# A change to a kernel

A Trainium2 kernel in raw Bass for eight cores. Each change is traced through the code before it is run; then its result is given, and at the end why.

## The inputs

From the reference program:

~~~python
D_MODEL = 1024
BATCH = 4
SEQ = 8192
DEPTH = 1
D_MIX = D_MODEL
D_CONV = D_MIX // 2
CONV_GROUPS = 8
CONV_GROUP_DIM = D_CONV // CONV_GROUPS
CONV_K_MIX = 3
DN_HEADS = 4
DN_HEAD_DIM = (D_MIX - D_CONV) // DN_HEADS
DN_QK = DN_HEADS * DN_HEAD_DIM
DN_V = DN_HEADS * DN_HEAD_DIM
CONV_K_QKV = 4
CHUNK = 64
FFN_HIDDEN = ((8 * D_MODEL // 3 + 255) // 256) * 256
N_MOD = 6
EPS = 1e-6
P_IN = 3 * D_CONV + 2 * DN_QK + 2 * DN_V + 2 * DN_HEADS
def setup_inputs(seed: int = 0) -> dict:
    key = jax.random.key(seed)
    ks = jax.random.split(key, 20)
    f32 = jnp.float32
    L, D = DEPTH, D_MODEL
    def normal(k, shape, scale):
        return jax.random.normal(k, shape, f32) * scale
    dt = jnp.exp(jax.random.uniform(ks[12], (L, DN_HEADS), f32) * (math.log(0.1) - math.log(0.001)) + math.log(0.001))
    return {
        'x': normal(ks[0], (BATCH, SEQ, D), 1.0),
        'c': normal(ks[1], (BATCH, D), 1.0),
        'w_ada': normal(ks[2], (L, D, N_MOD * D), 0.5 * D ** -0.5),
        'b_ada': normal(ks[3], (L, N_MOD * D), 0.02),
        'w_ada_final': normal(ks[4], (D, 2 * D), 0.5 * D ** -0.5),
        'b_ada_final': normal(ks[5], (2 * D,), 0.02),
        'g_norm_mix': 1.0 + normal(ks[6], (L, D), 0.1),
        'g_norm_ffn': 1.0 + normal(ks[7], (L, D), 0.1),
        'g_norm_final': 1.0 + normal(ks[8], (D,), 0.1),
        'w_in': normal(ks[9], (L, D, P_IN), D ** -0.5),
        'conv_w_mix': normal(ks[10], (L, CONV_K_MIX, D_CONV), CONV_K_MIX ** -0.5),
        'conv_w_qkv': normal(ks[11], (L, CONV_K_QKV, 2 * DN_QK + DN_V), CONV_K_QKV ** -0.5),
        'a_log': jnp.log(jax.random.uniform(ks[13], (L, DN_HEADS), f32, minval=1.0, maxval=16.0)),
        'dt_bias': dt + jnp.log(-jnp.expm1(-dt)),
        'g_conv_out': 1.0 + normal(ks[14], (L, D_CONV), 0.1),
        'g_dn_out': 1.0 + normal(ks[15], (L, DN_HEAD_DIM), 0.1),
        'w_out': normal(ks[16], (L, D_MIX, D), D_MIX ** -0.5),
        'w_gate_up': normal(ks[17], (L, D, 2 * FFN_HIDDEN), D ** -0.5),
        'w_down': normal(ks[18], (L, FFN_HIDDEN, D), FFN_HIDDEN ** -0.5),
    }
~~~

## The kernel

This version passes the check below. Parts that the changes do not touch are left out, as marked.

~~~python
import numpy as np
from contextlib import ExitStack
import concourse.bass as bass
import concourse.mybir as mybir
from concourse.bass_utils import run_bass_kernel_spmd
F32 = mybir.dt.float32
BF = mybir.dt.bfloat16
AF = mybir.ActivationFunctionType
ALU = mybir.AluOpType
AX = mybir.AxisListType
P = 128
D = 1024
TB = 512
# ... lines 14 to 27 left out
    def tick(self, *key, by=1):
        self.n += by
        self.now[key] = self.n
        return self.sem, by
    def dma(self, *key):
        return self.tick(*key, by=16)
    def at(self, *key):
        return self.sem, (1 if self.known is None else self.known[key])
# ... lines 36 to 46 left out
    at = [((i + 0.5) / len(a), n, i) for n, a in enumerate(lists) for i in range(len(a))]
    return [lists[n][i] for _, n, i in sorted(at)]
def emit(nblk_own, nblk_pre, known, counts):
    nc = bass.Bass("TRN2", target_bir_lowering=False)
    NTOK_OWN = nblk_own * TB
    NTOK_PRE = nblk_pre * TB
# ... lines 53 to 88 left out
    with ExitStack() as es:
        evs = []
        def ev(name):
            e = Ev(nc, es, name, known)
            evs.append(e)
            return e
# ... lines 95 to 113 left out
        cwq = sb("cwq", [P, 12, 4])
# ... lines 115 to 132 left out
        h1T = sb("h1T", [P, 8, TB], BF)
        modbc = sb("modbc", [P, 2, D])
        sh_o, gs_o = modbc[:, 0, :], modbc[:, 1, :]
        arena = sb("arena", [P, 28992])
# ... lines 137 to 149 left out
        qkvp = carve(3120, BF, 12)
# ... lines 151 to 159 left out
        kT, ktok, v, M = ([carve(1024, BF), s1[:, 1024 * i:1024 * i + 1024].bitcast(BF).rearrange("p (a b) -> p a b", a=4)]
                          for i in range(4))
        qT, W, T, Q, attn = (carve(1024, BF) for _ in range(5))
        Ef = carve(1024, F32, 2)
# ... lines 164 to 174 left out
        def set_of(b):
            return 0 if b >= nblk_pre else (nblk_pre - b) % 2
        def c4(tile, c):
            return tile[:, c, :].rearrange("p (a b) -> p a b", a=4)
        def full(b):
            return b >= nblk_pre
        ada_jobs = [(w_ada_d, 0, "pp", 0), (w_ada_d, 1, "pp", 1), (w_ada_d, 2, "gate", 0), (w_ada_d, 5, "gate", 1),
                    (w_ada_d, 3, "pp", 2), (w_ada_d, 4, "pp", 3), (w_adaf_d, 0, "mod", 0), (w_adaf_d, 1, "mod", 1)]
        NADA = 16
        NFOLD = 30
        NCAST = 48
        nad = min(nblk_pre - 1, 6)
        ncb = nblk_pre - 1
        f0 = min(2, nblk_pre - 1)
        nfb = nblk_pre - f0
        ada_of = [list(range(4 + 12 * b // nad, 4 + 12 * (b + 1) // nad)) if b < nad else [] for b in range(nblk_pre)]
        cast_of = [list(range(NCAST * b // ncb, NCAST * (b + 1) // ncb)) if b < ncb else [] for b in range(nblk_pre)]
        fold_of = [list(range(NFOLD * (b - f0) // nfb, NFOLD * (b - f0 + 1) // nfb + (b == LP))) if b >= f0 else []
                   for b in range(nblk_pre)]
        const_in, cmb_in, sel_in, wab_in, kw_in, vw_in = (
            ev(n) for n in ("const_in", "cmb_in", "sel_in", "wab_in", "kw_in", "vw_in"))
        stA_in, stB_in, brow_in, gfin_in = (ev(n) for n in ("stA_in", "stB_in", "brow_in", "gfin_in"))
        fold_in = [ev("fold0_in"), ev("fold1_in")]
        fold_out = [ev("fold0_out"), ev("fold1_out")]
        cast_a, cast_g = ev("cast_a"), ev("cast_g")
        xin_in = [ev("xin%d_in" % i) for i in range(4)]
        x_out = [ev("x%d_out" % i) for i in range(NT)]
        ring_in = [ev("ring%d_in" % i) for i in range(NSLOT)]
        setup_dve, setup_pool, setup_act, crep_dve, fold_pool, bc_mm, bc_dve = (
            ev(n) for n in ("setup_dve", "setup_pool", "setup_act", "crep_dve", "fold_pool", "bc_mm", "bc_dve"))
        ssx_act, rx_pool, xs_dve, xT_mm, hT_act, hT_dve = (
            ev(n) for n in ("ssx_act", "rx_pool", "xs_dve", "xT_mm", "hT_act", "hT_dve"))
# ... lines 207 to 212 stand in the diff
        Q0_dve, y_mm, t_mm, q_mm, W_dve, T_dve, Q_act, Qf_dve = (
            ev(n) for n in ("Q0_dve", "y_mm", "t_mm", "q_mm", "W_dve", "T_dve", "Q_act", "Qf_dve"))
        m_out, m_in, lane_dve, lane_out, T_in, T0_pool = (
            ev(n) for n in ("m_out", "m_in", "lane_dve", "lane_out", "T_in", "T0_pool"))
        p_mm, R_dve, v_mm, vs_dve, vn_act, ds_mm, Sd_pool, S_dve, Sb_act = (
            ev(n) for n in ("p_mm", "R_dve", "v_mm", "vs_dve", "vn_act", "ds_mm", "Sd_pool", "S_dve", "Sb_act"))
        o_mm, osq_act, os_dve, or_pool, on_dve, ot_mm, ot_act = (
            ev(n) for n in ("o_mm", "osq_act", "os_dve", "or_pool", "on_dve", "ot_mm", "ot_act"))
        h_mm, h_act, c_mm, u_dve, uh_pool, cm_mm, cm_act, gb_mm, ya_dve, ysq_act, ys_dve, yr_pool, yn_pool = (
            ev(n) for n in ("h_mm", "h_act", "c_mm", "u_dve", "uh_pool", "cm_mm", "cm_act", "gb_mm", "ya_dve", "ysq_act",
                            "ys_dve", "yr_pool", "yn_pool"))
        z_mm, z_act, op_mm, x1_dve = (ev(n) for n in ("z_mm", "z_act", "op_mm", "x1_dve"))
        fg_mm, fu_mm, fs_act, fa_dve, fd_mm, x2_dve = (
            ev(n) for n in ("fg_mm", "fu_mm", "fs_act", "fa_dve", "fd_mm", "x2_dve"))
        fin_act, fr_pool, fin_dve, fin_pool = (ev(n) for n in ("fin_act", "fr_pool", "fin_dve", "fin_pool"))
        def win_src(g):
            return win_bf[:, g * 512:(g + 1) * 512].rearrange("(k p) c -> p k c", p=P), 8, 512
        def wgu_src(g, up):
            wd = min(512, HID - g * 512)
            c0 = (HID if up else 0) + g * 512
            return wgu_bf[:, c0:c0 + wd].rearrange("(k p) c -> p k c", p=P), 8, wd
        def wdn_src(hf, G):
            n = min(8, NHC - G * 8)
            r0 = G * 8 * P
            return wdn_bf[r0:r0 + n * P, hf * 512:(hf + 1) * 512].rearrange("(k p) c -> p k c", p=P), n, 512
        plan = []
        slot_of = {}
        def load(key, src, cast, last):
# ... lines 241 to 281 left out
        def chunk_steps(b, skew):
            seq = [("base", b)] + [(s, b, lvl) for lvl in range(4, 7) for s in ("merge_y", "merge_t")]
            seq += [("st_p", b), ("st_v", b)] + ([("st_o", b)] if full(b) else []) + [("st_s", b)]
# ... lines 285 to 293 left out
        def prep_steps(b):
            out = [("conv_k", b, 1, h) for h in range(4)]
            out += [("conv_v", b, c) for c in range(NT)]
            if full(b):
# ... lines 298 to 301 left out
            for c in range(NT):
                dec += [("decay", b, c)]
                if full(b):
# ... lines 305 to 317 left out
        def proj_kv(b):
            out = [("halo_in", b)] + [("proj", b, 1, h) for h in range(4)] + [("proj", b, 2, h) for h in range(4)] + [("ab", b)]
            if full(b) or b == LP:
                out += [("proj", b, 0, h) for h in range(4)]
            return out + [("halo_out", b)]
        def proj_rest(b):
            out = [("z_gate", b, c) for c in range(NT)] if full(b) else []
# ... lines 325 to 327 left out
            if full(b):
# ... lines 329 to 334 left out
        def order():
# ... lines 336 to 340 left out
            for b in range(NB):
                nxt_n, nxt_T = norm_steps(b + 1, 0) if b + 1 < NB else ([], [])
                prep, dec = prep_steps(b)
                if not full(b):
# ... lines 345 to 380 left out
        def col4(b, c, at):
            return scx[set_of(b)][:, at + 4 * c:at + 4 * c + 4]
# ... lines 383 to 386 left out
        def psk(key):
            return ps[bank_of[key]]
        def pbk(key):
            return psb[bank_of[key]]
        def pe_program(pe):
# ... lines 392 to 427 left out
            def project(t, wt, j, hT, c0=0):
                n = TB - c0
                for kc in range(8):
                    mm = pe.matmul(t[:, 0:n], lhsT=wt[:, kc, j * P:(j + 1) * P], rhs=hT[:, kc, c0:TB], start=(kc == 0),
                                   stop=(kc == 7))
                return mm
            def project_tok(t, wt, c):
                for kc in range(8):
                    mm = pe.matmul(t[:], lhsT=h1T[:, kc, c * P:(c + 1) * P], rhs=wt[:, kc, :], start=(kc == 0), stop=(kc == 7))
                return mm
            def proj(b, t, h):
                if h == 0:
                    if full(b) or t == 0:
                        pe.wait_ge(*rin(("pj", b, t)))
                    elif b == 0:
                        pe.wait_ge(*(kw_in if t == 1 else vw_in).at())
                    if t == 1:
                        wait_hT(b, 0)
                wt = rtile(("pj", b, t)) if full(b) or t == 0 else ring[t - 1]
                bank = take("d", ("pj", b, t, h), (pj_act if h % 2 == 0 else pj_dve).at(b, t, h))
                project(bank, wt, h, h1T, 0 if full(b) or t else TB - P).then_inc(*pj_mm.tick(b, t, h))
            def ab(b):
                t = take("d", ("ab", b), scd.at(b, "xb"))
                if b == 0:
                    pe.wait_ge(*wab_in.at())
                for tt in range(NT):
                    for kc in range(8):
                        mm = pe.matmul(t[:, tt * 8:(tt + 1) * 8], lhsT=h1T[:, kc, tt * P:(tt + 1) * P], rhs=wab[:, kc, :],
# ... lines 456 to 461 stand in the diff
                    pe.wait_ge(*setup_dve.at("diag"))
                    pe.wait_ge(*halo_pool.at(b, "in"))
                    pe.wait_ge(*pj_act.at(b, t, 2))
                    pe.wait_ge(*pj_dve.at(b, t, 3))
                cc = t * 4 + h
                for tap in range(4):
                    mm = pe.matmul(bank[:], lhsT=diagq[:, cc, tap, :], rhs=qkvp[:, cc, 5 + tap:5 + tap + TB],
                                   start=(tap == 0), stop=(tap == 3))
                mm.then_inc(*ck_mm.tick(b, t, h))
            def conv_v(b, c):
                bank = take("n", ("cv", b, c), v_act.at(b, c))
                if c == 0:
                    pe.wait_ge(*pj_act.at(b, 2, 2))
                    pe.wait_ge(*pj_dve.at(b, 2, 3))
                for h in range(4):
                    for tap in range(4):
                        mm = pe.matmul(hs(bank, h), lhsT=qkvp[:, 8 + h, 5 + tap + c * P:5 + tap + (c + 1) * P],
                                       rhs=diagq[:, 8 + h, tap, :], start=(tap == 0), stop=(tap == 3))
                mm.then_inc(*cv_mm.tick(b, c))
            def sumsq(b):
                kt_, qt_ = M[set_of(b)], attn
                bank = take("n", ("ss", b), scd.at(b, "qe") if full(b) else sca.at(b, "lk"))
                pe.wait_ge(*ksq_dve.at(b, 1, 3))
                for t in ((1, 0) if full(b) else (1,)):
                    if t == 0:
                        pe.wait_ge(*ksq_dve.at(b, 0, 3))
                    for c in range(NT):
                        for h in range(4):
                            k_ = (1 - t) * 16 + c * 4 + h
                            mm = pe.matmul(bank[:, k_:k_ + 1], lhsT=(kt_ if t else qt_)[:, h, c * P:(c + 1) * P],
                                           rhs=onesb[:, 0:1], start=True, stop=True)
                mm.then_inc(*ss_mm.tick(b))
            def k_tok(b, c):
                take("n", ("kt", b, c), kt_act.at(b, c))
                for h in range(4):
                    pe.wait_ge(*ck_act.at(b, 1, h))
                    mm = pe.transpose(out=pbk(("kt", b, c))[:, h * P:(h + 1) * P], in_=kT[set_of(b)][:, h, c * P:(c + 1) * P],
                                      identity=identb[:])
                mm.then_inc(*kt_mm.tick(b, c))
            def scal1(b):
                t = take("n", ("gc", b), scd.at(b, "gl"))
                pe.wait_ge(*scd.at(b, "g"))
                pe.matmul(t[:, 0:16], lhsT=Uf, rhs=sc[:, CG], start=True, stop=True)
                pe.matmul(t[:, 16:32], lhsT=onesf, rhs=sc[:, CG], start=True, stop=True).then_inc(*gc_mm.tick(b))
            def rows(b):
                take("n", ("rows", b), rows_dve.at(b))
                pe.wait_ge(*scd.at(b, "split"))
                for i in range(3 if full(b) else 2):
# ... lines 510 to 512 left out
            def decay(b, c):
# ... lines 514 to 521 left out
                for h in range(4):
                    kc_ = kT[set_of(b)][:, h, c * P:(c + 1) * P]
                    mm = pe.matmul(hs(t, h), lhsT=kc_, rhs=kc_, start=True, stop=True)
                mm.then_inc(*g_mm.tick(b, c))
            def attn_(b, c):
# ... lines 527 to 536 left out
                t = take("n", ("a", b, c), attn_dve.at(b, c))
                for h in range(4):
                    pe.wait_ge(*ck_act.at(b, 0, h))
                    mm = pe.matmul(hs(t, h), lhsT=kT[set_of(b)][:, h, c * P:(c + 1) * P], rhs=qT[:, h, c * P:(c + 1) * P],
                                   start=True, stop=True)
                mm.then_inc(*a_mm.tick(b, c))
            def merge_y(b, c, lvl):
# ... lines 544 to 546 left out
                for h in range(4):
                    mm = pe.matmul(hs(t, h), lhsT=c4(M[set_of(b)], c)[:, h, :], rhs=c4(T, c)[:, h, :], start=False, stop=h == 3)
# ... lines 549 to 572 left out
            def st_p(b, c):
                t = take("n", ("p", b, c), R_dve.at(b, c))
                pe.wait_ge(*state_before(b, c))
                for h in range(4):
                    mm = pe.matmul(hs(t, h), lhsT=kT[set_of(b)][:, h, c * P:(c + 1) * P], rhs=Sbf[:, h, :],
                                   start=True, stop=True)
                mm.then_inc(*p_mm.tick(b, c))
            def st_v(b, c):
                t = take("n", ("v", b, c), vn_act.at(b, c) if full(b) else vs_dve.at(b, c))
                pe.wait_ge(*R_dve.at(b, c))
                pe.wait_ge(*Qf_dve.at(b, c))
                for h in range(4):
                    mm = pe.matmul(hs(t, h), lhsT=c4(Q, c)[:, h, :], rhs=c4(v[set_of(b)], c)[:, h, :], start=True, stop=True)
                mm.then_inc(*v_mm.tick(b, c))
            def st_o(b, c):
# ... lines 588 to 590 left out
                for h in range(4):
                    pe.matmul(hs(t, h), lhsT=qT[:, h, c * P:(c + 1) * P], rhs=Sbf[:, h, :], start=True, stop=False)
                    mm = pe.matmul(hs(t, h), lhsT=c4(attn, c)[:, h, :], rhs=c4(vnew, c % 2)[:, h, :], start=False, stop=True)
                mm.then_inc(*o_mm.tick(b, c))
            def st_s(b, c):
# ... lines 596 to 598 left out
                for h in range(4):
                    mm = pe.matmul(hs(t, h), lhsT=c4(ktok[set_of(b)], c)[:, h, :], rhs=c4(vnews, c % 2)[:, h, :],
                                   start=True, stop=True)
                mm.then_inc(*ds_mm.tick(b, c))
            def proj_h(b, j):
# ... lines 604 to 606 left out
                project(t, rtile(("h", b)), j, h1T, 0 if full(b) else TB - P).then_inc(*h_mm.tick(b, j))
            def proj_c(b, j):
# ... lines 609 to 611 left out
                project(t, rtile(("c", b)), j, h1T, 0 if full(b) else TB - P).then_inc(*c_mm.tick(b, j))
            def conv_m(b, c):
# ... lines 614 to 617 left out
                for j in range(4):
                    for tap in range(3):
                        mm = pe.matmul(hs(t, j), lhsT=ucv[:, j, 6 + tap + c * P:6 + tap + (c + 1) * P], rhs=diagm[:, j, tap, :],
                                       start=(tap == 0), stop=(tap == 2))
# ... lines 622 to 663 left out
            def ffn_down(b, hf, G):
# ... lines 665 to 667 left out
                for tt in range(NT):
                    if G == 0:
                        take("d", ("fd", b, hf, tt), x2_dve.at(b, hf, tt))
                    for j in range(n):
                        J = G * 8 + j
                        mm = pe.matmul(psk(("fd", b, hf, tt))[:], lhsT=actT[:, J, tt * P:(tt + 1) * P],
# ... lines 674 to 683 left out
        def sync_program(sp):
# ... lines 685 to 703 left out
            def setup():
                for out, in_ in ((cst[:], cst_d), (cTs[:], cT_d), (prm[:, c_negA:c_negA + 4], alog_d),
                                 (prm[:, c_dtb:c_dtb + 4], dtb_d), (prm[:, c_pm:c_pm + 1], pmask_d),
                                 (prm[:, c_gmix:c_gmix + 8], gmix_d), (bpp[:], bpp_d), (gpp[:], gpp_d), (cwm[:], cwm_d),
                                 (cwq[:], cwq_d)):
# ... lines 709 to 755 left out
            def decay(b, c):
# ... lines 757 to 759 left out
                sp.dma_start(out=M_dr[b % 2][:, c * 512:(c + 1) * 512], in_=M[set_of(b)][:, c, :]).then_inc(*m_out.dma(b, c))
            def lane_in(b):
                sp.wait_ge(*m_out.at(b, 3))
                if b:
                    sp.wait_ge(*lane_dve.at(b - 1, 8, 1))
# ... lines 765 to 769 left out
            def lane_store(b):
                sp.wait_ge(*lane_dve.at(b, "out"))
# ... lines 772 to 781 left out
            def proj(b, t, h):
                if h == 0 and (full(b) or t == 0):
# ... lines 784 to 813 left out
        def pool_program(pool):
# ... lines 815 to 818 left out
            def setup():
# ... lines 820 to 832 left out
                pool.memset(qkvp[:, :, 0:8], 0.0).then_inc(*halo_pool.tick(0, "in"))
                pool.wait_ge(*const_in.at())
                for cc in range(4, 12):
                    for j in range(4):
                        if (cc + j) % 2:
                            pool.tensor_scalar(out=diagq[:, cc, j, :], in0=identf, scalar1=cwq[:, cc, j:j + 1], scalar2=0.0,
                                               op0=ALU.mult, op1=ALU.add)
                pool.memset(halo[:], 0.0).then_inc(*setup_pool.tick("diag"))
            def mod_pp(g):
                if g == 0:
                    for cc in range(4):
                        for j in range(4):
                            pool.tensor_scalar(out=diagq[:, cc, j, :], in0=identf, scalar1=cwq[:, cc, j:j + 1], scalar2=0.0,
                                               op0=ALU.mult, op1=ALU.add)
                    for jj in range(4):
                        for j in range(3):
                            op = pool.tensor_scalar(out=diagm[:, jj, j, :], in0=identf, scalar1=cwm[:, jj, j:j + 1],
                                                    scalar2=0.0, op0=ALU.mult, op1=ALU.add)
# ... lines 851 to 861 left out
                    return
                src = stB[:, (i % 2) * 1024:(i % 2) * 1024 + 1024]
                pool.wait_ge(*fold_in[i % 2].at(i))
                if i == 0:
                    pool.wait_ge(*bc_dve.at(5))
                if i == 8:
                    pool.wait_ge(*bc_dve.at(7))
                if i < 8:
                    pool.tensor_scalar(out=src, in0=src, scalar1=prm[:, c_gmix + i:c_gmix + i + 1], scalar2=None, op0=ALU.mult
                                       ).then_inc(*fold_pool.tick(i, "g"))
                    pool.wait_ge(*fold_pool.at(i, "g"))
                if i > 1:
                    pool.wait_ge(*fold_out[i % 2].at(i - 2))
                pool.tensor_tensor(out=stB[:, 2048 + (i % 2) * 512:2560 + (i % 2) * 512].bitcast(BF), in0=src,
                                   in1=gates[:, 0 if i < 8 else 1, :], op=ALU.mult).then_inc(*fold_pool.tick(i))
            def norm(b, f, tt):
                pool.wait_ge(*ssx_act.at(b, f, tt))
                r = st[:, f, 4 + tt:5 + tt]
                before = norm_before(b, f)
                if before:
                    pool.wait_ge(*xs_dve.at(*before, tt))
                pool.tensor_scalar(out=r, in0=st[:, f, tt:tt + 1], scalar1=1.0 / D, scalar2=EPS, op0=ALU.mult, op1=ALU.add
                                   ).then_inc(*rx_pool.tick(b, f, tt, 0))
                pool.wait_ge(*rx_pool.at(b, f, tt, 0))
                if b == 0 and tt == 0:
                    pool.wait_ge(*setup_pool.at("half"))
                root(r, 1, rx_pool.tick(b, f, tt))
# ... lines 889 to 895 stand in the diff
                pool.wait_ge(*halo_pool.at(b - 1, "out"))
                pool.tensor_copy(out=qkvp[:, c0:12, 5:8], in_=halo[:, c0:12, 0:3]).then_inc(*halo_pool.tick(b, "in"))
                if full(b):
                    if b > nblk_pre:
                        pool.wait_ge(*cm_mm.at(b - 1, 3))
                    pool.wait_ge(*uh_pool.at(b - 1, "out"))
                    pool.tensor_copy(out=ucv[:, :, 6:8], in_=uhalo[:]).then_inc(*uh_pool.tick(b, "in"))
            def halo_out(b):
                pool.wait_ge(*pj_act.at(b, 2, 2))
                pool.wait_ge(*pj_dve.at(b, 2, 3))
                c0 = 4
                if full(b) or b == LP:
                    pool.wait_ge(*pj_act.at(b, 0, 2))
                    pool.wait_ge(*pj_dve.at(b, 0, 3))
                    c0 = 0
                pool.wait_ge(*halo_pool.at(b, "in"))
                if b == 0:
                    pool.wait_ge(*setup_pool.at("diag"))
                if b == LP:
                    pool.tensor_scalar(out=halo[:, c0:12, 0:3], in0=qkvp[:, c0:12, TB + 5:TB + 8],
                                       scalar1=prm[:, c_pm:c_pm + 1], scalar2=None, op0=ALU.mult
                                       ).then_inc(*halo_pool.tick(b, "out"))
                else:
                    pool.tensor_copy(out=halo[:, c0:12, 0:3], in_=qkvp[:, c0:12, TB + 5:TB + 8]
                                     ).then_inc(*halo_pool.tick(b, "out"))
            def u_halo(b):
                pool.wait_ge(*u_dve.at(b, 3))
                if b == LP:
                    pool.tensor_scalar(out=uhalo[:], in0=ucv[:, :, TB + 6:TB + 8], scalar1=prm[:, c_pm:c_pm + 1],
                                       scalar2=None, op0=ALU.mult).then_inc(*uh_pool.tick(b, "out"))
                else:
                    pool.wait_ge(*uh_pool.at(b, "in"))
                    pool.tensor_copy(out=uhalo[:], in_=ucv[:, :, TB + 6:TB + 8]).then_inc(*uh_pool.tick(b, "out"))
            def gate_b(b, c):
                r = st[:, 3, c * 8:c * 8 + 8]
                pool.wait_ge(*ys_dve.at(b, c))
                pool.tensor_scalar(out=r, in0=r, scalar1=1.0 / 64, scalar2=EPS, op0=ALU.mult, op1=ALU.add
# ... lines 933 to 954 left out
            def o_norm(b, c):
# ... lines 956 to 962 left out
                pool.tensor_tensor(out=r, in0=r, in1=st[:, 5, c * 4:c * 4 + 4], op=ALU.add).then_inc(*or_pool.tick(b, c, 1))
                pool.wait_ge(*or_pool.at(b, c, 1))
                root(r, 4, or_pool.tick(b, c))
            def final(b, tt):
# ... lines 967 to 970 left out
                pool.tensor_scalar(out=r, in0=st[:, 2, tt:tt + 1], scalar1=1.0 / D, scalar2=EPS, op0=ALU.mult, op1=ALU.add
# ... lines 972 to 975 left out
                pool.tensor_tensor(out=X[:, tt, :], in0=X[:, tt, :], in1=sh_o, op=ALU.add).then_inc(*fin_pool.tick(b, tt))
# ... lines 977 to 982 left out
        def dve_program(dve):
            def setup():
# ... lines 985 to 996 left out
                for cc in range(4, 12):
                    for j in range(4):
                        if (cc + j) % 2 == 0:
                            op = dve.tensor_scalar(out=diagq[:, cc, j, :], in0=identf, scalar1=cwq[:, cc, j:j + 1], scalar2=0.0,
                                                   op0=ALU.mult, op1=ALU.add)
                op.then_inc(*setup_dve.tick("diag"))
            def ada(jid):
                _, _, kind, i = ada_jobs[jid // 2]
                half = jid % 2
                t = psk(("ada", jid))
                dve.wait_ge(*bc_mm.at(jid))
                if kind == "pp":
# ... lines 1009 to 1012 left out
                    dve.tensor_reduce(out=ppr[:, i, half * 4:half * 4 + 4], in_=tmp, axis=AX.X, op=ALU.add
# ... lines 1014 to 1017 left out
                dve.tensor_tensor(out=row, in0=t[:], in1=row, op=ALU.add).then_inc(*bc_dve.tick(jid))
                if kind == "mod" and i == 1:
                    dve.wait_ge(*bc_dve.at(jid))
                    dve.wait_ge(*gfin_in.at())
                    dve.scalar_tensor_tensor(out=row, in0=row, scalar=1.0, in1=stB[:, 3072 + half * 512:3584 + half * 512],
                                             op0=ALU.add, op1=ALU.mult).then_inc(*bc_dve.tick("gs"))
            def mod_pp(g):
                dve.wait_ge(*bc_dve.at("red", 11 if g else 3))
                dve.tensor_tensor(out=ppr[:, 2 * g:2 * g + 2, :], in0=ppr[:, 2 * g:2 * g + 2, :], in1=bpp[:, 2 * g:2 * g + 2, :],
                                  op=ALU.add).then_inc(*bc_dve.tick("sum", g))
                dve.wait_ge(*bc_dve.at("sum", g))
                cg, ch = ((c_gsm, c_shm), (c_gsf, c_shf))[g]
                dve.scalar_tensor_tensor(out=prm[:, cg:cg + 8], in0=ppr[:, 2 * g + 1, :], scalar=1.0, in1=gpp[:, g, :],
                                         op0=ALU.add, op1=ALU.mult)
# ... lines 1032 to 1037 left out
            def norm_T(b, f, kp):
# ... lines 1039 to 1042 left out
                dve.wait_ge(*xT_mm.at(b, f, kp))
                if kp == 1:
                    dve.wait_ge(*bc_dve.at("pp", f))
                for k2 in range(2):
                    kc = kp * 2 + k2
                    op = dve.tensor_scalar(out=hT[:, kc, :], in0=pbk(("xT", b, f, kp))[:, k2 * 512:(k2 + 1) * 512],
                                           scalar1=prm[:, cg + kc:cg + kc + 1], scalar2=prm[:, ch + kc:ch + kc + 1],
                                           op0=ALU.mult, op1=ALU.add)
                op.then_inc(*hT_dve.tick(b, f, kp))
            def proj(b, t, h):
                if h % 2 == 0:
                    return
                dve.wait_ge(*pj_mm.at(b, t, h))
                if b:
                    dve.wait_ge(*halo_pool.at(b - 1, "out"))
                c0 = 0 if full(b) or t else TB - P
                dve.tensor_copy(out=qkvp[:, t * 4 + h, 8 + c0:8 + TB], in_=psk(("pj", b, t, h))[:, 0:TB - c0]
                                ).then_inc(*pj_dve.tick(b, t, h))
            def ab(b):
                t = psk(("ab", b))[:, 0:32].rearrange("p (a b) -> p a b", a=4)
                dve.wait_ge(*ab_mm.at(b))
                if b:
                    dve.wait_ge(*scd.at(b - 1, "sp"))
                    dve.wait_ge(*sca.at(b - 1, "abs"))
                dve.tensor_tensor(out=sc[:, 0:16].rearrange("p (a b) -> p a b", a=4), in0=t[:, :, 0:4],
                                  in1=bch(prm[:, c_dtb:c_dtb + 4]), op=ALU.add)
                dve.tensor_scalar(out=sc[:, 16:32].rearrange("p (a b) -> p a b", a=4), in0=t[:, :, 4:8], scalar1=-1.0,
                                  scalar2=None, op0=ALU.mult).then_inc(*scd.tick(b, "xb"))
# ... lines 1071 to 1076 stand in the diff
                        dve.wait_ge(*y_mm.at(b - 1, 3, 6))
                    elif b > 1:
                        dve.wait_ge(*y_mm.at(b - 2, 3, 6))
# ... lines 1080 to 1085 stand in the diff
                    if b > nblk_pre:
                        dve.wait_ge(*or_pool.at(b - 1, 3, 1))
                    dve.tensor_scalar(out=st[:, 5, 0:16], in0=psk(("ss", b))[:, 16:32], scalar1=P * EPS,
                                      scalar2=P * EPS * EPS, op0=ALU.mult, op1=ALU.add).then_inc(*scd.tick(b, "qe"))
            def scal0(b):
                dve.wait_ge(*sca.at(b, "l"))
                if b:
                    dve.wait_ge(*scd.at(b - 1, "aM"))
                dve.scalar_tensor_tensor(out=sc[:, SPL], in0=sc[:, X32], scalar=0.0, in1=sc[:, XL], op0=ALU.max, op1=ALU.add
                                         ).then_inc(*scd.tick(b, "sp"))
                dve.wait_ge(*scd.at(b, "sp"))
                if b:
                    dve.wait_ge(*gc_mm.at(b - 1))
                else:
                    dve.wait_ge(*setup_dve.at("negA"))
                dve.tensor_tensor(out=sc[:, CG].rearrange("p (a b) -> p a b", a=4),
                                  in0=sc[:, 160:176].rearrange("p (a b) -> p a b", a=4),
                                  in1=bch(prm[:, c_negA:c_negA + 4]), op=ALU.mult).then_inc(*scd.tick(b, "g"))
            def scal1(b):
                dve.wait_ge(*gc_mm.at(b))
                if b:
                    dve.wait_ge(*scd.at(b - 1, "V"))
                dve.tensor_copy(out=sc[:, GCL], in_=psk(("gc", b))[:, 0:32]).then_inc(*scd.tick(b, "gl"))
            def scal2(b):
                gc, gl, lk = sc[:, 192:208], sc[:, 208:224], sc[:, LK]
                ex, V, R1 = sc[:, EXI], sc[:, CV], sc[:, CR]
                n = 48 if full(b) else 32
                dve.wait_ge(*scd.at(b, "gl"))
# ... lines 1114 to 1117 left out
                dve.scalar_tensor_tensor(out=ex[:, 0:16], in0=lk, scalar=-0.5, in1=gc, op0=ALU.mult, op1=ALU.add)
# ... lines 1119 to 1121 left out
                dve.scalar_tensor_tensor(out=V[:, 16:32], in0=gc, scalar=-2.0, in1=ex[:, 0:16], op0=ALU.mult, op1=ALU.add
                                         ).then_inc(*scd.tick(b, "b"))
                dve.tensor_tensor(out=V[:, 0:16], in0=ex[:, 0:16], in1=ex[:, 16:32], op=ALU.add).then_inc(*scd.tick(b, "aM"))
                if full(b):
                    dve.tensor_copy(out=V[:, 32:48], in_=gc)
                dve.wait_ge(*scd.at(b, "b"))
                dve.tensor_tensor(out=ex[:, 32:48], in0=V[:, 16:32], in1=gl, op=ALU.add).then_inc(*scd.tick(b, "V"))
# ... lines 1129 to 1145 left out
                x_ = scx[set_of(b)]
                dve.tensor_scalar(out=x_[:, 64:96], in0=x_[:, 0:32], scalar1=-1.0, scalar2=None, op0=ALU.mult
                                  ).then_inc(*scd.tick(b, "neg"))
            def rows(b):
                n = 48 if full(b) else 32
# ... lines 1151 to 1154 left out
            def decay(b, c):
                i = 0 if full(b) else c % 2
                dve.wait_ge(*g_mm.at(b, c))
                dve.wait_ge(*ef_act.at(b, c, 0))
                dve.tensor_tensor(out=M[set_of(b)][:, c, :], in0=psk(("g", b, c))[:], in1=Ef[:, i, :], op=ALU.mult
                                  ).then_inc(*M_dve.tick(b, c))
            def attn_(b, c):
                dve.wait_ge(*a_mm.at(b, c))
                dve.wait_ge(*ef_act.at(b, c, 1))
                dve.tensor_tensor(out=attn[:, c, :], in0=psk(("a", b, c))[:], in1=Ef[:, 1, :], op=ALU.mult
                                  ).then_inc(*attn_dve.tick(b, c))
                qc = qT[:, :, c * P:(c + 1) * P]
                dve.tensor_tensor(out=qc, in0=qc, in1=Erow, op=ALU.mult).then_inc(*qd_dve.tick(b, c))
            def lane(b, i):
                pr, y = Ef[:, 0, :], Ef[:, 1, 0:64]
                def at(t, off, *dims):
                    return bass.AP(t.tensor, t.offset + off, [list(t.ap[0])] + [list(d) for d in dims])
                if i == 0:
# ... lines 1173 to 1175 left out
                    if full(b):
                        dve.wait_ge(*attn_dve.at(b, 3))
                    dve.tensor_copy(out=at(lane_Z[:], 16, [34, 8]), in_=at(lane_M[:], 1, [34, 8])
                                    ).then_inc(*lane_dve.tick(b, 1, 4))
                    dve.wait_ge(*lane_dve.at(b, 1, 4))
                if i == 0:
# ... lines 1182 to 1185 left out
                    op.then_inc(*lane_dve.tick(b, 2, 1))
                    dve.wait_ge(*lane_dve.at(b, 2, 1))
                    dve.tensor_tensor(out=y[:, 0:16], in0=pr[:, 0:16], in1=pr[:, 16:32], op=ALU.add).then_inc(*lane_dve.tick(b, 2, 2))
                    dve.wait_ge(*lane_dve.at(b, 2, 2))
# ... lines 1190 to 1193 left out
                    op.then_inc(*lane_dve.tick(b, 2, 3))
                    dve.wait_ge(*lane_dve.at(b, 2, 3))
                    dve.tensor_tensor(out=at(lane_Z[:], 32, [68, 4], [16, 2], [1, 2]), in0=at(pr, 0, [4, 4], [2, 2], [1, 2]),
                                      in1=at(pr, 16, [4, 4], [2, 2], [1, 2]), op=ALU.add).then_inc(*lane_dve.tick(b, 2, 4))
                    dve.wait_ge(*lane_dve.at(b, 2, 4))
                if i in (1, 2):
# ... lines 1200 to 1205 left out
                    op.then_inc(*lane_dve.tick(b, n, 1))
                    dve.wait_ge(*lane_dve.at(b, n, 1))
                    dve.tensor_reduce(out=y[:, 0:8 * n], in_=pr.rearrange("p (x k) -> p x k", k=n)[:, 0:8 * n, :], axis=AX.X,
                                      op=ALU.add).then_inc(*lane_dve.tick(b, n, 2))
                    dve.wait_ge(*lane_dve.at(b, n, 2))
# ... lines 1211 to 1214 left out
                    op.then_inc(*lane_dve.tick(b, n, 3))
                    dve.wait_ge(*lane_dve.at(b, n, 3))
                    for p_ in range(m):
                        op = dve.tensor_reduce(out=at(lane_Z[:], p_ * 34 * n + 16 * n, [16, n], [1, n]),
                                               in_=at(pr, p_ * n ** 3, [n * n, n], [n, n], [1, n]), axis=AX.X, op=ALU.add)
                    op.then_inc(*lane_dve.tick(b, n, 4))
                    dve.wait_ge(*lane_dve.at(b, n, 4))
                if i == 3:
                    if b:
                        dve.wait_ge(*lane_out.at(b - 1))
                    dve.tensor_copy(out=lane_T[:], in_=lane_Z[:]).then_inc(*lane_dve.tick(b, "out"))
# ... lines 1226 to 1236 left out
            def merge_t(b, c, lvl):
                if lvl < 6:
                    dve.wait_ge(*t_mm.at(b, c, lvl))
                    dve.tensor_copy(out=T[:, c, :], in_=psk(("t", b, c, lvl))[:]).then_inc(*T_dve.tick(b, c, lvl))
# ... lines 1241 to 1245 left out
            def st_p(b, c):
                dve.wait_ge(*p_mm.at(b, c))
                dve.wait_ge(*v_act.at(b, c))
                vc = c4(v[set_of(b)], c)
                for h in range(4):
                    op = dve.scalar_tensor_tensor(out=vc[:, h, :], in0=hs(psk(("p", b, c)), h),
                                                  scalar=col4(b, c, NS1_)[:, h:h + 1], in1=vc[:, h, :], op0=ALU.mult, op1=ALU.add)
# ... lines 1253 to 1257 left out
            def st_s(b, c):
# ... lines 1259 to 1264 left out
                dve.tensor_tensor(out=S32, in0=Sd, in1=ps3(("s", b, c)), op=ALU.add).then_inc(*S_dve.tick(b, c))
# ... lines 1266 to 1269 left out
            def o_norm(b, c):
# ... lines 1271 to 1273 left out
                dve.tensor_reduce(out=st[:, 4, c * 4:c * 4 + 4], in_=osq, axis=AX.X, op=ALU.add).then_inc(*os_dve.tick(b, c))
                dve.wait_ge(*or_pool.at(b, c))
                dve.wait_ge(*z_act.at(b, c))
                for h in range(4):
                    op = dve.scalar_tensor_tensor(out=c4(zs, c)[:, h, :], in0=hs(psk(("o", b, c)), h),
# ... lines 1279 to 1281 left out
            def proj_c(b, j):
                dve.wait_ge(*c_mm.at(b, j))
                dve.wait_ge(*h_act.at(b, j))
                c0 = 0 if full(b) else TB - P
                h_ = hcb[:, j % 2, :] if full(b) else Erow[:, j, :]
                if b > nblk_pre:
                    dve.wait_ge(*uh_pool.at(b - 1, "out"))
                dve.tensor_tensor(out=ucv[:, j, 8 + c0:8 + TB], in0=psk(("c", b, j))[:, 0:TB - c0], in1=h_, op=ALU.mult
                                  ).then_inc(*u_dve.tick(b, j))
            def gate_b(b, c):
# ... lines 1292 to 1296 left out
                dve.tensor_tensor(out=ya[:, c % 2, :], in0=psk(("gb", b, c))[:], in1=cvt[:, c % 2, :], op=ALU.mult
# ... lines 1298 to 1301 left out
                dve.tensor_reduce(out=st[:, 3, c * 8:c * 8 + 8], in_=cvt[:, c % 2, :].rearrange("p (a b) -> p a b", a=8), axis=AX.X,
                                  op=ALU.add).then_inc(*ys_dve.tick(b, c))
            def out_proj(b, tt):
# ... lines 1305 to 1307 left out
                for hf in range(2):
                    cols = slice(hf * 512, (hf + 1) * 512)
                    dve.wait_ge(*op_mm.at(b, tt, hf))
                    dve.tensor_tensor(out=X[:, tt, cols], in0=psk(("op", b, tt, hf))[:], in1=xtile(1, tt)[:, cols], op=ALU.add
                                      ).then_inc(*x1_dve.tick(b, tt, hf))
            def ffn_up(b, J):
                dve.wait_ge(*fu_mm.at(b, J))
                dve.wait_ge(*fs_act.at(b, J))
                dve.tensor_tensor(out=actT[:, J, :], in0=psk(("fu", b, J))[:], in1=sl[:, J % 2, :], op=ALU.mult
                                  ).then_inc(*fa_dve.tick(b, J))
            def ffn_down(b, hf, G):
# ... lines 1319 to 1321 left out
                for tt in range(NT):
                    dve.wait_ge(*fd_mm.at(b, hf, G, tt))
                    dve.wait_ge(*x1_dve.at(b, tt, hf))
                    dve.tensor_tensor(out=X[:, tt, cols], in0=psk(("fd", b, hf, tt))[:], in1=X[:, tt, cols], op=ALU.add
# ... lines 1326 to 1340 left out
        def act_program(act):
# ... lines 1342 to 1357 left out
                if before:
                    act.wait_ge(*xT_mm.at(*before, 3))
                    act.wait_ge(*rx_pool.at(*before, tt))
                if f and b > nblk_pre:
                    act.wait_ge(*fin_act.at(b - 1, tt))
                act.activation(out=xsb[:, tt, :], in_=src, func=AF.Square, accum_out=st[:, f, tt:tt + 1]
                               ).then_inc(*ssx_act.tick(b, f, tt))
            def norm_T(b, f, kp):
                if kp % 2:
                    return
                cg, ch = ((c_gsm, c_shm), (c_gsf, c_shf))[f]
                hT = h2T if f else h1T
                act.wait_ge(*xT_mm.at(b, f, kp))
                if kp == 0:
                    act.wait_ge(*bc_dve.at("pp", f))
                for k2 in range(2):
                    kc = kp * 2 + k2
                    op = act.activation(out=hT[:, kc, :], in_=pbk(("xT", b, f, kp))[:, k2 * 512:(k2 + 1) * 512], func=AF.Identity,
                                        scale=prm[:, cg + kc:cg + kc + 1], bias=prm[:, ch + kc:ch + kc + 1])
                op.then_inc(*hT_act.tick(b, f, kp))
            def proj(b, t, h):
                if h % 2:
                    return
                act.wait_ge(*pj_mm.at(b, t, h))
                if b:
                    act.wait_ge(*halo_pool.at(b - 1, "out"))
                c0 = 0 if full(b) or t else TB - P
# ... lines 1385 to 1392 stand in the diff
                act.activation(out=v[set_of(b)][:, c, :], in_=psk(("cv", b, c))[:], func=AF.Silu).then_inc(*v_act.tick(b, c))
            def k_tok(b, c):
                act.wait_ge(*kt_mm.at(b, c))
                act.activation(out=ktok[set_of(b)][:, c, :], in_=pbk(("kt", b, c))[:, 0:512], func=AF.Copy
                               ).then_inc(*kt_act.tick(b, c))
            def scal0(b):
                act.wait_ge(*scd.at(b, "xb"))
                if b:
                    act.wait_ge(*scd.at(b - 1, "sp"))
                act.activation(out=sc[:, XABS], in_=sc[:, X32], func=AF.Abs).then_inc(*sca.tick(b, "abs"))
                act.wait_ge(*sca.at(b, "abs"))
                act.activation(out=sc[:, XE], in_=sc[:, XABS], func=AF.Exp, scale=-1.0).then_inc(*sca.tick(b, "e"))
                act.wait_ge(*sca.at(b, "e"))
                act.activation(out=sc[:, XL], in_=sc[:, XE], func=AF.Ln, bias=1.0).then_inc(*sca.tick(b, "l"))
            def sumsq(b):
                act.wait_ge(*ss_mm.at(b))
                if b:
                    act.wait_ge(*scd.at(b - 1, "V"))
                act.activation(out=sc[:, LK], in_=psk(("ss", b))[:, 0:16], func=AF.Ln, bias=EPS).then_inc(*sca.tick(b, "lk"))
            def scal2(b):
                act.wait_ge(*scd.at(b, "V"))
                if b > 1:
                    act.wait_ge(*scd.at(b - 2, "neg"))
                act.activation(out=scx[set_of(b)][:, 0:64], in_=sc[:, EXI], func=AF.Exp).then_inc(*sca.tick(b, "ex"))
            def decay(b, c):
                i = 0 if full(b) else c % 2
                act.wait_ge(*em_mm.at(b, c))
                k_ = c - 1 if full(b) else c - 2
                if k_ >= 0:
# ... lines 1422 to 1428 stand in the diff
                act.wait_ge(*er_mm.at(b, c))
                if c:
                    act.wait_ge(*qd_dve.at(b, c - 1))
                elif b > nblk_pre:
                    act.wait_ge(*os_dve.at(b - 1, 3))
                act.activation(out=flat(Erow), in_=psk(("er", b, c))[:], func=AF.Exp).then_inc(*er_act.tick(b, c))
                act.wait_ge(*ea_mm.at(b, c))
                if c:
                    act.wait_ge(*attn_dve.at(b, c - 1))
                act.activation(out=Ef[:, 1, :], in_=psk(("ea", b, c))[:], func=AF.Exp).then_inc(*ef_act.tick(b, c, 1))
            def merge_t(b, c, lvl):
                if lvl < 6:
                    act.wait_ge(*q_mm.at(b, c, lvl))
                    act.activation(out=Q[:, c, :], in_=psk(("q", b, c, lvl))[:], func=AF.Copy).then_inc(*Q_act.tick(b, c, lvl))
            def st_v(b, c):
                if full(b):
                    act.wait_ge(*vs_dve.at(b, c))
                    act.activation(out=vnew[:, c % 2, :], in_=psk(("v", b, c))[:], func=AF.Copy).then_inc(*vn_act.tick(b, c))
            def st_s(b, c):
                act.wait_ge(*S_dve.at(b, c))
                act.activation(out=Sbf, in_=S32, func=AF.Copy).then_inc(*Sb_act.tick(b, c))
                if b == LP and c == 3:
                    act.wait_ge(*S_dve.at("masked"))
                    act.activation(out=Sbf, in_=S32, func=AF.Copy).then_inc(*Sb_act.tick("masked"))
            def o_norm(b, c):
                act.wait_ge(*o_mm.at(b, c))
                act.wait_ge(*(os_dve.at(b, c - 1) if c else qd_dve.at(b, 3)))
                act.activation(out=flat(osq), in_=psk(("o", b, c))[:], func=AF.Square).then_inc(*osq_act.tick(b, c))
            def proj_h(b, j):
                act.wait_ge(*h_mm.at(b, j))
                if full(b):
                    if j > 1:
                        act.wait_ge(*u_dve.at(b, j - 2))
                    act.activation(out=hcb[:, j % 2, :], in_=psk(("h", b, j))[:], func=AF.Copy).then_inc(*h_act.tick(b, j))
                else:
                    if j == 0:
                        act.wait_ge(*bc_dve.at("red", 11))
                    act.activation(out=Erow[:, j, :], in_=psk(("h", b, j))[:, 0:P], func=AF.Copy).then_inc(*h_act.tick(b, j))
            def conv_m(b, c):
# ... lines 1468 to 1472 left out
                act.activation(out=cvt[:, c % 2, :], in_=psk(("cm", b, c))[:], func=AF.Copy).then_inc(*cm_act.tick(b, c))
# ... lines 1474 to 1476 left out
            def z_gate(b, c):
                act.wait_ge(*z_mm.at(b, c))
                act.activation(out=zs[:, c, :], in_=psk(("z", b, c))[:], func=AF.Silu).then_inc(*z_act.tick(b, c))
# ... lines 1480 to 1483 left out
            def ffn_up(b, J):
# ... lines 1485 to 1490 left out
                act.activation(out=sl[:, J % 2, :], in_=psk(("fg", b, J))[:], func=AF.Silu).then_inc(*fs_act.tick(b, J))
# ... lines 1492 to 1537 left out
def make_in_maps(inp, nblk_own=8, nblk_pre=8):
# ... lines 1539 to 1553 left out
    cwq = f(inp['conv_w_qkv'][0])
    cw_qkv = np.ascontiguousarray(cwq.T.reshape(12, 128, 4).transpose(1, 0, 2))
# ... lines 1556 to 1565 left out
    n_own = nblk_own * TB
    n_pre = nblk_pre * TB
# ... lines 1568 to 1570 left out
    for core in range(8):
# ... lines 1572 to 1577 left out
        m["pmask"] = np.full((P, 1), float(half), np.float32)
# ... lines 1579 to 1582 left out
def kernel(**inputs):
# ... lines 1584 to 1588 left out
    B, S_, _ = inputs['x'].shape
    out = np.empty((B, S_, D), np.float32)
    halfS = S_ // 2
    for core in range(8):
# ... lines 1593 to 1595 left out
~~~

## The check

Each version is built for the chip and then run in the instruction-level simulator with its race detector on. The run must end, and the outputs must be finite and agree with the reference within bounds. A version can fail by a data race, a semaphore race, a deadlock, NaN or inf, wrong values, a read of memory that it has not written, or a refusal by the build. The simulator fills memory that was never written with NaN and refuses most reads of bytes that still belong to an earlier tile.

## Change 1, to the kernel above

~~~diff
--- before.py
+++ after.py
@@ -207,6 +207,7 @@
         pj_mm, pj_act, pj_dve, halo_pool = (ev(n) for n in ("pj_mm", "pj_act", "pj_dve", "halo_pool"))
         ab_mm, ck_mm, ck_act, ksq_dve, ss_mm, cv_mm, v_act, kt_mm, kt_act = (
             ev(n) for n in ("ab_mm", "ck_mm", "ck_act", "ksq_dve", "ss_mm", "cv_mm", "v_act", "kt_mm", "kt_act"))
+        ck_dve = ev("ck_dve")
         sca, scd, gc_mm, rows_mm, rows_dve = (ev(n) for n in ("sc_act", "sc_dve", "gc_mm", "rows_mm", "rows_dve"))
         em_mm, ef_act, g_mm, M_dve, er_mm, er_act, ea_mm, a_mm, attn_dve, qd_dve = (
             ev(n) for n in ("em_mm", "ef_act", "g_mm", "M_dve", "er_mm", "er_act", "ea_mm", "a_mm", "attn_dve", "qd_dve"))
@@ -456,6 +457,8 @@
                                        start=(kc == 0), stop=(kc == 7))
                 mm.then_inc(*ab_mm.tick(b))
             def conv_k(b, t, h):
+                if full(b):
+                    return
                 bank = take("n", ("ck", b, t, h), ck_act.at(b, t, h))
                 if h == 0:
                     pe.wait_ge(*setup_pool.at("diag"))
@@ -889,7 +892,9 @@
             def halo_in(b):
                 if b == 0:
                     return
-                pool.wait_ge(*(ck_mm.at(b - 1, 0, 3) if full(b - 1) else cv_mm.at(b - 1, 3)))
+                if full(b - 1):
+                    pool.wait_ge(*ck_dve.at(b - 1, 0, 3, 3))
+                pool.wait_ge(*cv_mm.at(b - 1, 3))
                 if b - 2 >= nblk_pre:
                     pool.wait_ge(*fd_mm.at(b - 2, 1, 2, 3))
                 c0 = 0 if full(b) else 4
@@ -1071,6 +1076,7 @@
             def conv_k(b, t, h):
                 src = (kT[set_of(b)] if t else qT)[:, h, :]
                 dst = (M[set_of(b)] if t else attn)[:, h, :]
+                conv_taps(b, t, h)
                 dve.wait_ge(*ck_act.at(b, t, h))
                 if t and h == 0 and b:
                     if full(b) and b > nblk_pre:
@@ -1080,6 +1086,26 @@
                 if t == 0 and h == 0 and b > nblk_pre:
                     dve.wait_ge(*o_mm.at(b - 1, 3))
                 dve.tensor_tensor(out=dst, in0=src, in1=src, op=ALU.mult).then_inc(*ksq_dve.tick(b, t, h))
+            def conv_taps(b, t, h):
+                if not full(b):
+                    return
+                cc, acc = t * 4 + h, Ef[:, h % 2, :]
+                if h == 0:
+                    dve.wait_ge(*halo_pool.at(b, "in"))
+                    dve.wait_ge(*pj_act.at(b, t, 2))
+                    dve.wait_ge(*pj_dve.at(b, t, 3))
+                if t == 1 and h < 2:
+                    if b > nblk_pre:
+                        dve.wait_ge(*attn_dve.at(b - 1, 3))
+                    dve.wait_ge(*lane_dve.at(b - 1, "out"))
+                else:
+                    dve.wait_ge(*(ck_act.at(b, t, h - 2) if h > 1 else ck_act.at(b, 1, h + 2)))
+                dve.tensor_scalar(out=acc, in0=qkvp[:, cc, 5:5 + TB], scalar1=cwq[:, cc, 0:1], scalar2=None, op0=ALU.mult
+                                  ).then_inc(*ck_dve.tick(b, t, h, 0))
+                for tap in range(1, 4):
+                    dve.wait_ge(*ck_dve.at(b, t, h, tap - 1))
+                    dve.scalar_tensor_tensor(out=acc, in0=qkvp[:, cc, 5 + tap:5 + tap + TB], scalar=cwq[:, cc, tap:tap + 1],
+                                             in1=acc, op0=ALU.mult, op1=ALU.add).then_inc(*ck_dve.tick(b, t, h, tap))
             def sumsq(b):
                 if full(b):
                     dve.wait_ge(*sca.at(b, "lk"))
@@ -1385,8 +1411,9 @@
                 act.activation(out=qkvp[:, t * 4 + h, 8 + c0:8 + TB], in_=psk(("pj", b, t, h))[:, 0:TB - c0], func=AF.Copy
                                ).then_inc(*pj_act.tick(b, t, h))
             def conv_k(b, t, h):
-                act.wait_ge(*ck_mm.at(b, t, h))
-                act.activation(out=(kT[set_of(b)] if t else qT)[:, h, :], in_=psk(("ck", b, t, h))[:], func=AF.Silu
+                act.wait_ge(*(ck_dve.at(b, t, h, 3) if full(b) else ck_mm.at(b, t, h)))
+                act.activation(out=(kT[set_of(b)] if t else qT)[:, h, :], in_=Ef[:, h % 2, :] if full(b) else psk(("ck", b, t, h))[:],
+                               func=AF.Silu
                                ).then_inc(*ck_act.tick(b, t, h))
             def conv_v(b, c):
                 act.wait_ge(*cv_mm.at(b, c))
@@ -1422,7 +1449,9 @@
                     act.wait_ge(*M_dve.at(b, k_))
                 elif full(b) and b > nblk_pre:
                     act.wait_ge(*M_dve.at(b - 1, 3))
-                if b and c < (1 if full(b) else 2):
+                if full(b) and c == 0:
+                    act.wait_ge(*ck_act.at(b, 0, 3))
+                if b and not full(b) and c < 2:
                     act.wait_ge(*lane_dve.at(b - 1, "out"))
                 act.activation(out=Ef[:, i, :], in_=psk(("em", b, c))[:], func=AF.Exp).then_inc(*ef_act.tick(b, c, 0))
             def attn_(b, c):
~~~

### Trace

1. Hunks in order.
 - A new event `ck_dve`, so one more semaphore.
 - PE `conv_k` returns at once when `full(b)`. That removes its PSUM bank, its matmuls and its `h == 0` waits.
 - Pool `halo_in` now waits on `ck_dve(b-1,0,3,3)` when block b-1 is full, and always on `cv_mm(b-1,3)`.
 - DVE `conv_k` calls `conv_taps` first.
 - The new `conv_taps` reads `qkvp` and `cwq` and accumulates in `Ef[:, h % 2, :]`.
 - ACT `conv_k` takes its input from `Ef` for full blocks.
 - ACT `decay` swaps the lane wait for `ck_act(b,0,3)` in full blocks.

2. Event counts. `ck_dve` is incremented only by DVE, by 1, in program order: (b,1,0,0) to (b,1,0,3), up to (b,0,3,3). ACT waits on tap 3 and Pool on (0,3,3). `ck_mm` is now ticked only for pre blocks. The printed waits on it are ACT's pre branch and nothing else, so no printed wait names a key that never ticks.

3. Operands. `Ef = carve(1024, F32, 2)` gives 2 x 512 fp32, and `acc` is [128, 512]. `qkvp[:, cc, 5+tap:5+tap+TB]` ends at column 520 for tap 3, where `8+TB` = 520, so it is in bounds. `cwq[:, cc, tap:tap+1]` is a [P,1] fp32 scalar, which the Trainium skill allows on the Vector engine. ACT reads SBUF `Ef`, which is legal. Taps 1 to 3 each wait on `ck_dve` of the tap before, so the in-place accumulation is ordered. The arithmetic gives the same convolution, with cc = t*4+h as before.

4. Does `Ef` get overwritten early inside a block? t=1, h=0 and 1 wait for the lane end (and for `attn_dve(b-1,3)` when b > nblk_pre). t=1, h=2 waits `ck_act(b,1,0)` and h=3 waits `ck_act(b,1,1)`. t=0, h=0 waits `ck_act(b,1,2)`, h=1 waits (1,3), h=2 waits (0,0). Each slot is read by ACT before reuse. Then `decay(b,0)` has ACT wait `ck_act(b,0,3)` before writing slot 0, and slot 1 follows on the same queue. The lane wait removed there is carried through `ck_dve`, since DVE waited for `lane_dve(b-1,"out")`. Closed.

5. Can the lane wait block DVE on itself? `lane(b-1)` runs on DVE, so it must precede `conv_taps(b,1,0)` in the step list. For b > nblk_pre, the existing wait on `y_mm(b-1,3,6)` in the same step already requires the merges of b-1, and so its lane, to come earlier. For b = nblk_pre the existing wait names only b-2; the position of LP's lane is in the unprinted `order()`. It stays a possibility with no printed support.

6. Writes of `kT` and `qT` by ACT used to follow `ck_mm(b)`, hence every earlier PE reader. Is that lost? For consecutive full blocks, DVE `st_p(b-1,3)` waits `p_mm(b-1,3)`, and `S32` is updated only after `ds_mm(b-1,3)`, issued after `o_mm(b-1,3)` on PE. By the skill, matmuls complete in program order. The old order had to list those chunk steps before `conv_k(b)` for `kT` to survive, so DVE meets those waits before the taps, and `ck_dve` passes them to ACT. For the first full block `kT` set 0 last belonged to b-2. Closed on that reading.

7. Overwriting `qkvp`. ACT `proj(b+1)` follows its own `ck_act(b,0,3)`, which waited for the last tap; DVE's projections follow its own wait on `ck_act(b,0,3)`. `halo_in(b+1)` waits `ck_dve(b,0,3,3)` for the taps and `cv_mm(b,3)` for the value convolution. The write-after-read side is covered.

8. Now the waits that left with PE `conv_k`. At `h == 0` it executed `pe.wait_ge(*halo_pool.at(b, "in"))` and waits on `pj_act(b,t,2)` and `pj_dve(b,t,3)`. For full blocks none runs on PE any more. Who on PE still reads `qkvp`? `conv_v(b, c)`, with `lhsT=qkvp[:, 8 + h, 5 + tap + c * P:...]`. For c=0, tap 0 that is columns 5 to 132, and columns 5, 6, 7 are the halo.

9. Who writes those bytes? Pool: `tensor_copy(out=qkvp[:, c0:12, 5:8], in_=halo[:, c0:12, 0:3]).then_inc(*halo_pool.tick(b, "in"))`. `conv_v` at c=0 waits on `v_act`'s bank release through `take`, then `pj_act(b,2,2)` and `pj_dve(b,2,3)`. Do those projections imply the halo? ACT and DVE `proj` wait on `pj_mm(b,t,h)` and `halo_pool.at(b - 1, "out")`. That is the previous block's save, which Pool finishes before `halo_in(b)` writes. Neither waits on (b,"in"). So neither printed projection wait orders the Pool copy before the matmul.

10. Could another path supply it? DVE `conv_taps` waits `halo_pool.at(b, "in")`, but that serves DVE, and ACT through `ck_dve`. PE learns of it through `k_tok` (`ck_act(b,1,h)`) or `sumsq` (`ksq_dve(b,1,3)`). `prep_steps` lists `conv_k(b,1,0..3)` and then `conv_v(b,0..3)` before the `dec` list, so `conv_v(b,0)` can come first. Its `take` waits for the earlier user of an "n" bank, and the full block's ck banks no longer stand there. A step woven between them could release a bank through ACT or DVE after the taps; that weaving is in unprinted lines. `conv_m` may also wait on `uh_pool(b,"in")`, but its place is unprinted too.

11. The first full block, b = nblk_pre, already exposes the pair: Pool writes columns 5 to 7, PE reads them, with no printed wait between. Later full blocks repeat it. In the pre blocks PE's wait in `conv_k(b,1,0)` still precedes `conv_v`, so those stay ordered.

12. Weighing. The `Ef` reuse, the tap chain and the halo write-after-read close. The possible lane cycle rests on unprinted order. The leading fault is the value convolution's halo read, whose only printed PE wait was removed. An accidental order through woven bank releases could hide it. The forecast is an unordered Pool write and PE read of `qkvp`, reported as a data race at the first full block.

Verdict before the run: it fails with a data race (chance of passing: 30 in 100).

### Result

The version failed with a data race.

~~~text
RaceCondition: Single-core race (core 0)
READ(arena) without proper synchronization with prior op WRITE(arena) which is Pool instruction #292, but this READ is only synchronized with Pool instructions through #291.
Prior Instruction I-22190 :  PL TensorCopy out=[dt.bfloat16@arena_set+16389:[[57984, 128], [520, 12], [1, 3]]] in=[dt.bfloat16@halo_set:[[48, 128], [4, 12], [1, 3]]]  update:S[s_halo_pool]++1
Current Instruction I-5468 :  PE Matmult out=[dt.float32@ps5_set:[[512, 128], [1, 128]]] in=[dt.bfloat16@diagq_set+4096:[[6144, 128], [1, 128]], dt.bfloat16@arena_set+20549:[[57984, 128], [1, 128]]] start_tensor_calc=True stop_tensor_calc=False tile_size=(128, 128) tile_position=(0, 0) 
~~~

## Trying a fix

Steps 8 to 10 found this. Pool #292 writes columns 5 to 7 of all 12 `qkvp` chunks; the PE read at 20549 is 16384 + 8*520 + 5, chunk 8, in `conv_v(b, 0)`. PE must wait for `halo_pool.at(b, "in")` there.

~~~diff
--- before.py
+++ after.py
@@ -475,4 +475,6 @@
                 bank = take("n", ("cv", b, c), v_act.at(b, c))
                 if c == 0:
+                    if full(b):
+                        pe.wait_ge(*halo_pool.at(b, "in"))
                     pe.wait_ge(*pj_act.at(b, 2, 2))
                     pe.wait_ge(*pj_dve.at(b, 2, 3))
~~~

The wait puts the Pool copy before the first value convolution of each full block, and later chunks follow in PE order. Pool's `halo_in(b)` needs only work of earlier blocks, as before, so no new cycle is seen. The tick already exists and no count changes. What remains is a second fault the race may have hidden: the lane wait of `conv_taps` at `nblk_pre`, or a reuse of `Ef` or `kT` that rests on unprinted order. Chance of passing: 72 in 100.

The patched version passed the check.

The pass confirms that the missing wait was the reported fault and that no second one stood behind it; the lane wait at `nblk_pre` and the reuse of `Ef` and `kT` hold in this check. The patched version was not run on a chip. The patch cures the fault. The printed lines show no other place to mend.

## Why change 1 failed

The deciding rule comes from the code: a wait orders only the engine that executes it and the work it leads to. Before the change, `conv_k(b, 1, 0)` made the halo wait on PE, and `prep_steps` lists it before `conv_v`, so queue order protected the read. The Trainium skill's architecture page says engines have separate streams synchronised only through semaphores, so a chip could multiply stale halo columns (not run).

The trace in hindsight. The forecast was right. Steps 8 and 9 decided it.

One step is false. Step 9 says "waits on `v_act`'s bank release through `take`", but ACT ticks `v_act(b, c)` only after `cv_mm(b, c)`, so that count cannot precede this matmul. Step 10 words it as the earlier bank user.

Step 10's possible cover through woven bank releases is settled for the reported read: none reached PE. Step 12's "first full block" is likely; the message names no block. Step 5's lane order rested on the unprinted `order()`; the patched version keeps that wait and passes, so it closes no cycle there. Steps 6 and 7 also leaned on unprinted order, and the pass shows no fault in it.

To carry over. When work moves from one engine to another and its old step is skipped, list every wait that step made on the old engine, and check whether later steps on that engine still read or write the bytes those waits covered.
